# RWKV-7 chunk recurrence: full-width tensor-engine transposes for BT and the output, with a new placement of heads in the Y accumulator

A Trainium2 kernel in Tile, reviewed for correctness before it was run.

## The reference

~~~python
import math
import jax, jax.numpy as jnp
from jax import lax
import numpy as np
D_MODEL = 1024
BATCH = 1
SEQ = 1024
DEPTH = 2
DEC_BATCH = 1
DEC_SEQ = 64
PAST_LEN = 128
CHUNK = 64
N_A = DEPTH // 2
N_B = DEPTH - N_A
RMS_EPS = 1e-5
RW_HEAD = 64
RW_HEADS = D_MODEL // RW_HEAD
D_DECAY_LORA = 64
D_AAA_LORA = 64
D_GATE_LORA = 160
LNX_EPS = 64e-5
HEAD_DIM = 64
N_Q_HEADS = D_MODEL // HEAD_DIM
N_KV_HEADS = 4
GROUP = N_Q_HEADS // N_KV_HEADS
WINDOW = 128
WIN_CHUNKS = WINDOW // CHUNK
ROT_DIM = HEAD_DIM // 4
ROPE_THETA = 500000.0
ATTN_SCALE = 1.0 / math.sqrt(HEAD_DIM)
NEG_INF = -1e30
D_FF = ((8 * D_MODEL // 3 + 255) // 256) * 256
kernel_name = "yoco_rwkv7_swa_sink_stream_step"
def rmsnorm(x, g):
    xf = x.astype(jnp.float32)
    y = xf * lax.rsqrt(jnp.mean(xf * xf, axis=-1, keepdims=True) + RMS_EPS)
    return (y * g.astype(jnp.float32)).astype(x.dtype)
def swiglu(x, w_in, w_out):
    gu = x @ w_in
    return (jax.nn.silu(gu[..., :D_FF]) * gu[..., D_FF:]) @ w_out
def partial_rope(x, pos):
    half = ROT_DIM // 2
    inv = jnp.power(jnp.float32(ROPE_THETA), -jnp.arange(half, dtype=jnp.float32) * (2.0 / ROT_DIM))
    ang = pos.astype(jnp.float32)[:, None] * inv[None, :]
    cos = jnp.cos(ang)[None, :, None, :]
    sin = jnp.sin(ang)[None, :, None, :]
    xr = x[..., :ROT_DIM].astype(jnp.float32)
    x1, x2 = xr[..., :half], xr[..., half:]
    rot = jnp.concatenate([x1 * cos - x2 * sin, x2 * cos + x1 * sin], axis=-1).astype(x.dtype)
    return jnp.concatenate([rot, x[..., ROT_DIM:]], axis=-1)
def rwkv7_time_mix(x, shift_prev, s0, mu, w_rkv, w0, w1, w2, a0, a1, a2, g1, g2,
                   k_k, k_a, r_k, lnx_w, lnx_b, w_o):
    f32 = jnp.float32
    bsz, t_len, _ = x.shape
    x_prev = jnp.concatenate([shift_prev[:, None, :].astype(x.dtype), x[:, :-1]], axis=1)
    xx = x_prev - x
    xr = x + xx * mu[0]
    xw = x + xx * mu[1]
    xk = x + xx * mu[2]
    xv = x + xx * mu[3]
    xa = x + xx * mu[4]
    xg = x + xx * mu[5]
    r = xr @ w_rkv[0]
    k = xk @ w_rkv[1]
    v = xv @ w_rkv[2]
    w_log = -jax.nn.softplus(-(w0 + jnp.tanh(xw @ w1) @ w2)) - 0.5
    decay = jnp.exp(-jnp.exp(w_log.astype(f32)))
    a = jax.nn.sigmoid(a0 + (xa @ a1) @ a2)
    g = jax.nn.sigmoid(xg @ g1) @ g2
    def heads(t):
        return t.astype(f32).reshape(bsz, t_len, RW_HEADS, RW_HEAD)
    kk = heads(k * k_k)
    kk = kk * lax.rsqrt(jnp.maximum(jnp.sum(kk * kk, axis=-1, keepdims=True), 1e-24))
    k = k * (1 + (a - 1) * k_a)
    rh, kh, vh, wh, ah = heads(r), heads(k), heads(v), heads(decay), heads(a)
    a_vec = -kk
    b_vec = kk * ah
    def step(s, inp):
        r_t, w_t, k_t, v_t, a_t, b_t = inp
        sa = jnp.einsum('bhvk,bhk->bhv', s, a_t)
        s = s * w_t[:, :, None, :] + sa[..., None] * b_t[:, :, None, :] + v_t[..., None] * k_t[:, :, None, :]
        return s, jnp.einsum('bhvk,bhk->bhv', s, r_t)
    seq_in = tuple(jnp.swapaxes(t, 0, 1) for t in (rh, wh, kh, vh, a_vec, b_vec))
    s_fin, y = lax.scan(step, s0.astype(f32), seq_in)
    y = jnp.swapaxes(y, 0, 1)
    yc = y - jnp.mean(y, axis=-1, keepdims=True)
    yn = yc * lax.rsqrt(jnp.mean(yc * yc, axis=-1, keepdims=True) + LNX_EPS)
    yn = yn.reshape(bsz, t_len, D_MODEL) * lnx_w.astype(f32) + lnx_b.astype(f32)
    bonus = (jnp.sum(rh * kh * r_k.astype(f32), axis=-1, keepdims=True) * vh).reshape(bsz, t_len, D_MODEL)
    out = ((yn + bonus) * g.astype(f32)).astype(x.dtype) @ w_o
    return out, x[:, -1], s_fin.astype(s0.dtype)
def shared_kv(h, kv_norm, w_kv, b_kv, pos):
    bsz, t_len, _ = h.shape
    kv = rmsnorm(h, kv_norm) @ w_kv + b_kv
    k = kv[..., :N_KV_HEADS * HEAD_DIM].reshape(bsz, t_len, N_KV_HEADS, HEAD_DIM)
    v = kv[..., N_KV_HEADS * HEAD_DIM:].reshape(bsz, t_len, N_KV_HEADS, HEAD_DIM)
    return partial_rope(k, pos), v
def sink_softmax(scores, sinks):
    sk = sinks.astype(jnp.float32)[:, :, None, None]
    m = jnp.maximum(jnp.max(scores, axis=-1, keepdims=True), sk)
    p = jnp.exp(scores - m)
    return p / (jnp.sum(p, axis=-1, keepdims=True) + jnp.exp(sk - m))
def swa_band_attention(q, k, v, sinks):
    bsz, t_len = q.shape[:2]
    n_chunks = t_len // CHUNK
    qc = q.reshape(bsz, n_chunks, CHUNK, N_KV_HEADS, GROUP, HEAD_DIM)
    def band(t):
        tc = t.reshape(bsz, n_chunks, CHUNK, N_KV_HEADS, HEAD_DIM)
        tp = jnp.pad(tc, ((0, 0), (WIN_CHUNKS, 0), (0, 0), (0, 0), (0, 0)))
        return jnp.concatenate([tp[:, j:j + n_chunks] for j in range(WIN_CHUNKS + 1)], axis=2)
    kb, vb = band(k), band(v)
    s = jnp.einsum('bnqhgd,bnkhd->bnhgqk', qc, kb, preferred_element_type=jnp.float32) * ATTN_SCALE
    key_chunk = (jnp.arange(n_chunks)[:, None] - WIN_CHUNKS
                 + jnp.arange((WIN_CHUNKS + 1) * CHUNK)[None, :] // CHUNK)
    valid = key_chunk >= 0
    s = jnp.where(valid[None, :, None, None, None, :], s, NEG_INF)
    p = sink_softmax(s, sinks)
    o = jnp.einsum('bnhgqk,bnkhd->bnqhgd', p.astype(v.dtype), vb)
    return o.reshape(bsz, t_len, N_Q_HEADS * HEAD_DIM)
def swa_cached_attention(q, k_all, v_all, sinks):
    bsz, t_len = q.shape[:2]
    s = jnp.einsum('bqhgd,bkhd->bhgqk', q, k_all, preferred_element_type=jnp.float32) * ATTN_SCALE
    p = sink_softmax(s, sinks)
    o = jnp.einsum('bhgqk,bkhd->bqhgd', p.astype(v_all.dtype), v_all)
    return o.reshape(bsz, t_len, N_Q_HEADS * HEAD_DIM)
def setup_inputs(seed: int = 0) -> dict:
    key = jax.random.key(seed)
    ks = iter(jax.random.split(key, 48))
    nrm = lambda shape, scale: jax.random.normal(next(ks), shape, jnp.float32) * scale
    gain = lambda shape: 1.0 + nrm(shape, 0.02)
    D = D_MODEL
    KVW = N_KV_HEADS * HEAD_DIM
    QW = N_Q_HEADS * HEAD_DIM
    return {
        "x_prompt": nrm((BATCH, SEQ, D), 1.0),
        "x_sample": nrm((DEC_BATCH, DEC_SEQ, D), 1.0),
        "state_wkv": nrm((N_A, DEC_BATCH, RW_HEADS, RW_HEAD, RW_HEAD), 0.5),
        "state_shift": nrm((N_A, DEC_BATCH, D), 1.0),
        "cache_k": nrm((DEC_BATCH, WINDOW, N_KV_HEADS, HEAD_DIM), 1.0),
        "cache_v": nrm((DEC_BATCH, WINDOW, N_KV_HEADS, HEAD_DIM), 1.0),
        "norm_mix": gain((DEPTH, D)),
        "norm_ffn": gain((DEPTH, D)),
        "rw_mu": jax.random.uniform(next(ks), (N_A, 6, D), jnp.float32),
        "rw_w_rkv": nrm((N_A, 3, D, D), D ** -0.5),
        "rw_w0": -1.5 + nrm((N_A, D), 1.0),
        "rw_w1": nrm((N_A, D, D_DECAY_LORA), D ** -0.5),
        "rw_w2": nrm((N_A, D_DECAY_LORA, D), 0.1 * D_DECAY_LORA ** -0.5),
        "rw_a0": nrm((N_A, D), 0.1),
        "rw_a1": nrm((N_A, D, D_AAA_LORA), D ** -0.5),
        "rw_a2": nrm((N_A, D_AAA_LORA, D), 0.5 * D_AAA_LORA ** -0.5),
        "rw_g1": nrm((N_A, D, D_GATE_LORA), D ** -0.5),
        "rw_g2": nrm((N_A, D_GATE_LORA, D), D_GATE_LORA ** -0.5),
        "rw_k_k": 0.85 + nrm((N_A, D), 0.02),
        "rw_k_a": gain((N_A, D)),
        "rw_r_k": nrm((N_A, RW_HEADS, RW_HEAD), 0.1),
        "rw_lnx_w": gain((N_A, D)),
        "rw_lnx_b": nrm((N_A, D), 0.02),
        "rw_w_o": nrm((N_A, D, D), D ** -0.5),
        "kv_norm": gain((D,)),
        "w_kv": nrm((D, 2 * KVW), D ** -0.5),
        "b_kv": nrm((2 * KVW,), 0.02),
        "w_q": nrm((N_B, D, QW), D ** -0.5),
        "b_q": nrm((N_B, QW), 0.02),
        "attn_sinks": nrm((N_B, N_KV_HEADS, GROUP), 1.0),
        "w_o": nrm((N_B, QW, D), QW ** -0.5),
        "b_o": nrm((N_B, D), 0.02),
        "ffn_w_in": nrm((DEPTH, D, 2 * D_FF), D ** -0.5),
        "ffn_w_out": nrm((DEPTH, D_FF, D), D_FF ** -0.5),
        "norm_final": gain((D,)),
    }
def reference(x_prompt, x_sample, state_wkv, state_shift, cache_k, cache_v,
              norm_mix, norm_ffn, rw_mu, rw_w_rkv, rw_w0, rw_w1, rw_w2, rw_a0, rw_a1, rw_a2,
              rw_g1, rw_g2, rw_k_k, rw_k_a, rw_r_k, rw_lnx_w, rw_lnx_b, rw_w_o,
              kv_norm, w_kv, b_kv, w_q, b_q, attn_sinks, w_o, b_o, ffn_w_in, ffn_w_out, norm_final):
    def run(x, pos, shift0, s0, win_k, win_v):
        bsz, t_len, _ = x.shape
        shifts, states = [], []
        k_all = v_all = k_state = v_state = None
        for l in range(DEPTH):
            h = rmsnorm(x, norm_mix[l])
            if l < N_A:
                h, sh, st = rwkv7_time_mix(h, shift0[l], s0[l], rw_mu[l], rw_w_rkv[l], rw_w0[l], rw_w1[l],
                                           rw_w2[l], rw_a0[l], rw_a1[l], rw_a2[l], rw_g1[l], rw_g2[l],
                                           rw_k_k[l], rw_k_a[l], rw_r_k[l], rw_lnx_w[l], rw_lnx_b[l],
                                           rw_w_o[l])
                shifts.append(sh)
                states.append(st)
            else:
                if l == N_A:
                    k_new, v_new = shared_kv(x, kv_norm, w_kv, b_kv, pos)
                    if win_k is None:
                        k_all, v_all = k_new, v_new
                    else:
                        k_all = jnp.concatenate([win_k.astype(k_new.dtype), k_new], axis=1)
                        v_all = jnp.concatenate([win_v.astype(v_new.dtype), v_new], axis=1)
                    k_state, v_state = k_all[:, -WINDOW:], v_all[:, -WINDOW:]
                j = l - N_A
                q = (h @ w_q[j] + b_q[j]).reshape(bsz, t_len, N_Q_HEADS, HEAD_DIM)
                q = partial_rope(q, pos).reshape(bsz, t_len, N_KV_HEADS, GROUP, HEAD_DIM)
                if win_k is None:
                    o = swa_band_attention(q, k_all, v_all, attn_sinks[j])
                else:
                    o = swa_cached_attention(q, k_all, v_all, attn_sinks[j])
                h = o @ w_o[j] + b_o[j]
            x = x + h
            x = x + swiglu(rmsnorm(x, norm_ffn[l]), ffn_w_in[l], ffn_w_out[l])
        return rmsnorm(x, norm_final), jnp.stack(states), jnp.stack(shifts), k_state, v_state
    bp = x_prompt.shape[0]
    pos_p = jnp.arange(x_prompt.shape[1], dtype=jnp.int32)
    pos_s = PAST_LEN + jnp.arange(x_sample.shape[1], dtype=jnp.int32)
    shift_zero = jnp.zeros((N_A, bp, D_MODEL), x_prompt.dtype)
    wkv_zero = jnp.zeros((N_A, bp, RW_HEADS, RW_HEAD, RW_HEAD), x_prompt.dtype)
    y_prompt, wkv_p, shift_p, k_p, v_p = run(x_prompt, pos_p, shift_zero, wkv_zero, None, None)
    y_sample, wkv_s, shift_s, k_s, v_s = run(x_sample, pos_s, state_shift, state_wkv, cache_k, cache_v)
    return (y_prompt, y_sample, wkv_p, shift_p, k_p, v_p, wkv_s, shift_s, k_s, v_s)
_drawn_inputs = setup_inputs
def setup_inputs(seed=0):
    import zlib
    import numpy as np
    out = dict(_drawn_inputs(seed))
    spreads = {}
    factors = {'norm_ffn': 2.966,
     'rw_w1': 6.173,
     'rw_w2': 5.738,
     'rw_k_k': 30.844,
     'rw_lnx_w': 4.653,
     'rw_lnx_b': 4.156,
     'kv_norm': 8.184,
     'b_kv': 8.128,
     'b_q': 8.0,
     'attn_sinks': 64.0,
     'b_o': 16.154,
     'norm_final': 23.221}
    for name, (base, spread) in spreads.items():
        noise = np.random.default_rng([zlib.crc32(name.encode()), seed]).standard_normal(out[name].shape)
        drawn = base * np.exp(spread * noise) if base else spread * noise
        out[name] = __import__('jax').numpy.asarray(drawn.astype(out[name].dtype))
    for name, factor in factors.items():
        out[name] = (out[name] * factor).astype(out[name].dtype)
    return out
~~~

## The kernel before

This version passed the check below.

Parts that the change does not touch are left out, as marked.

~~~python
import math
from collections import deque, namedtuple
from contextlib import ExitStack
import concourse.bass as bass
import concourse.tile as tile
from concourse import mybir
from concourse._compat import with_exitstack
F32 = mybir.dt.float32
F32R = mybir.dt.float32r
AF = mybir.ActivationFunctionType
ALU = mybir.AluOpType
AX = mybir.AxisListType
PSUM = bass.MemoryType.PSUM
DRAM = bass.MemoryType.DRAM
EM05 = math.exp(-0.5)
LNX_EPS = 64e-5
def bc(ap, n):
    return ap.unsqueeze(len(ap.shape)).broadcast_to(list(ap.shape) + [n])
def mid(ap, n):
    return ap.unsqueeze(1).broadcast_to([ap.shape[0], n] + list(ap.shape[1:]))
class Two:
    def __init__(self, tc):
# ... lines 23 to 27 left out
    def __exit__(self, *a):
        self.pe, self.tc.cur_priority = self.tc.cur_priority, self.rest
        return False
class Rwkv:
    def __init__(self, tc, sb, ps, cst, scr):
# ... lines 33 to 35 left out
    def t(self, shape, tag, bufs=1, dt=F32):
        self.n += 1
        return self.sb.tile(shape, dt, name=f"r_{tag}_{self.n}", tag=tag, bufs=bufs)
    def p(self, shape, tag, bufs):
        self.n += 1
        return self.ps.tile(shape, F32, name=f"p_{tag}_{self.n}", tag=tag, bufs=bufs)
    def pp(self):
        return self.p([128, 512], "rp", 2)
    def pc(self):
        return self.p([128, 512], "rc", 2)
    def mm(self, *a, **k):
        with self.two:
            self.nc.tensor.matmul(*a, **k)
    def tr(self, *a):
        with self.two:
            self.nc.tensor.transpose(*a)
    def tmp(self, n=64):
        return self.t([128, 8, 65], "rt", 3)[:, :, :n]
    def start(self):
        nc = self.nc
        self.W = self.sb.tile([128, 8, 64], F32, name="W", tag="W", bufs=1)
        nc.gpsimd.memset(self.W, 0.0)
    def prep(self, ch):
        nc, c = self.nc, self.c
        V, S, G = nc.vector, nc.scalar, nc.gpsimd
# ... lines 61 to 63 left out
        s = self.t([128, 8, 64], "r_s", 2)
        flat = lambda x: x.rearrange("p a b -> p (a b)")
        for x, n in ((s, "s"), (k, "k"), (a, "a"), (r, "r")):
            nc.sync.dma_start(flat(x), self.scr[n][ch])
        kkr, sq = self.tmp(), self.tmp()
        G.tensor_tensor(out=kkr, in0=k, in1=bc(c["k_k"], 64), op=ALU.mult)
        S.activation(sq, kkr, AF.Square)
        pn = self.pp()[0:64, 0:16].rearrange("p (par j) -> p par j", par=2)
        for j in range(8):
            self.mm(pn[:, :, j], lhsT=sq[:, j, :], rhs=c["bd"][:, 0:128:64], start=True, stop=True)
        n4 = self.t([128, 32], "n4")
        for q in range(4):
# ... lines 76 to 81 left out
        IP, P = s, self.tmp(65)
# ... lines 83 to 86 left out
        PC = self.t([128, 8], "PC", 3)
        V.tensor_copy(PC, P[:, :, 63])
        AR = self.t([128, 8, 2, 64], "AR", 3)
        BK = self.t([128, 8, 2, 64], "BK")
        V.tensor_tensor(out=AR[:, :, 1, :], in0=r, in1=P, op=ALU.mult)
        kp = self.t([128, 8, 64], "rkr")
        V.scalar_tensor_tensor(out=kp, in0=a, scalar=-1.0, in1=bc(c["k_a"], 64), op0=ALU.add, op1=ALU.mult)
        V.scalar_tensor_tensor(out=kp, in0=kp, scalar=1.0, in1=k, op0=ALU.add, op1=ALU.mult)
        V.tensor_tensor(out=BK[:, :, 1, :], in0=kp, in1=IP, op=ALU.mult)
        V.tensor_tensor(out=a, in0=a, in1=kkr, op=ALU.mult)
        V.tensor_tensor(out=BK[:, :, 0, :], in0=a, in1=IP, op=ALU.mult)
        V.scalar_tensor_tensor(out=AR[:, :, 0, :], in0=kkr, scalar=-1.0, in1=Pex, op0=ALU.mult, op1=ALU.mult)
        G.tensor_tensor(out=kp, in0=kp, in1=r, op=ALU.mult)
        G.tensor_tensor(out=kp, in0=kp, in1=bc(c["r_k"], 64), op=ALU.mult)
        X = self.t([128, 16, 128], "G", 2)
        flat2 = lambda x: x.rearrange("p a b -> p (a b)")
        for g in range(2):
            ps = [self.pp().rearrange("p (a b) -> p a b", a=4) for _ in range(2)]
            for i in range(4):
                for par in range(2):
                    h = slice(64 * par, 64 * par + 64)
                    self.mm(ps[par][:, i, :], lhsT=flat2(BK[h, 4 * g + i]), rhs=flat2(AR[h, 4 * g + i]), start=True, stop=True)
            for par in range(2):
                V.tensor_tensor(out=X[:, 8 * par + 4 * g:8 * par + 4 * g + 4, :], in0=ps[par], in1=mid(c["mask"], 4), op=ALU.mult)
        vf = self.t([128, 8, 64], "vf", 3)
        nc.sync.dma_start(flat(vf), self.scr["v"][ch])
        pb = self.pp()
        self.mm(pb, lhsT=c["bd"], rhs=flat(kp), start=True, stop=True)
        V.tensor_tensor(out=flat(vf), in0=pb, in1=flat(vf), op=ALU.mult)
        return dict(AR=AR, BK=BK, X=X, PC=PC, vf=vf, nl=nl)
    def prep2(self, d):
        nc = self.nc
        V, S = nc.vector, nc.scalar
        AR, X = d["AR"], d["X"]
        d["W"] = self.inverse(X, d["nl"])
        Xh = X.rearrange("p (par j) t -> p j par t", par=2)
        V.tensor_copy(Xh[0:64, :, 0, 0:64], AR[0:64, :, 0, :])
        S.copy(Xh[0:64, :, 1, 0:64], AR[64:128, :, 0, :])
        flat2 = lambda x: x.rearrange("p a b -> p (a b)")
        BT = d["BT"] = self.t([128, 16, 64], "BT")
        ps = [self.pp().rearrange("p (a b) -> p a b", a=8) for _ in range(2)]
        for i in range(8):
            for par in range(2):
                h = slice(64 * par, 64 * par + 64)
                self.tr(ps[par][:, i, :], flat2(d["BK"][h, i]), self.c["id"][h, h])
        for par in range(2):
            S.copy(BT[:, 8 * par:8 * par + 8, :], ps[par])
    def inverse(self, X, nl):
        nc, c = self.nc, self.c
        V, S, G = nc.vector, nc.scalar, nc.gpsimd
        W = self.W
        Xh = X.rearrange("p (par j) t -> p j par t", par=2)
        st = self.t([128, 1024], "f4", 2)
        for q in range(4):
            d = 32 * (q % 2)
            src = Xh[d:d + 32, :, q // 2, d:d + 32].rearrange("p j t -> p t j").unsqueeze(2).broadcast_to([32, 32, 4, 8])
            S.copy(st[32 * q:32 * q + 32].rearrange("p (t g j) -> p t g j", g=4, j=8), src)
        N12 = self.t([128, 8, 32], "in12")
        S.copy(N12[0:32], Xh[0:32, :, 0, 32:64])
        S.copy(N12[64:96], Xh[0:32, :, 1, 32:64])
        NL = self.t([128, 1024], "f4", 2)
        V.transpose(out=NL, in_=st)
        NL = NL.rearrange("p (a b) -> p a b", a=32)
        V.tensor_tensor(out=NL, in0=NL, in1=mid(nl, 32), op=ALU.mult)
        one = NL.rearrange("p a b -> p (a b)")[:, 32:1024:66]
        ev = NL.rearrange("p (a two) b -> p a two b", two=2)
        Z = self.t([128, 1024], "f4", 2).rearrange("p (h c r b) -> p h c r b", h=2, c=4, r=4)
        tm = Z.rearrange("p h c r b -> p (h c r b)")[:, 0:512].rearrange("p (a b) -> p a b", b=32)
        V.tensor_tensor(out=tm, in0=bc(one, 32), in1=ev[:, :, 0, :], op=ALU.mult)
        V.tensor_tensor(out=ev[:, :, 1, :], in0=ev[:, :, 1, :], in1=tm, op=ALU.add)
        for i in (0, 3):
            V.tensor_tensor(out=Z[:, :, i], in0=c["xl0"].rearrange("p (h a b) -> p h a b", h=2, a=4),
                            in1=nl.unsqueeze(1).unsqueeze(1).broadcast_to([128, 2, 4, 32]), op=ALU.mult)
        for j in range(30, 0, -2):
            a, b = (0, 3) if j % 4 else (3, 0)
            part = [(h, (j // 4 + 1 - h) // 2) for h in range(2) if (j // 4 + 1 - h) // 2 < 4]
            for h, r0 in part:
                n = 4 - r0
                V.tensor_tensor(out=Z[:, h, 1:3, r0:4, 0:j],
                                in0=Z[:, h, a, r0:4, j:j + 2].rearrange("p r c -> p c r").unsqueeze(3).broadcast_to([128, 2, n, j]),
                                in1=NL[:, j:j + 2, 0:j].unsqueeze(2).broadcast_to([128, 2, n, j]), op=ALU.mult)
            for h, r0 in part:
                V.tensor_reduce(out=Z[:, h, b, r0:4, 0:j], in_=Z[:, h, min(a, 1):min(a, 1) + 3, r0:4, 0:j].rearrange("p c r j -> p r j c"),
                                axis=AX.X, op=ALU.add)
        XL = Z[:, :, 0]
        q4 = lambda x: x.rearrange("p h r (q f) -> p h (r q) f", f=4)[:, :, :, 0:2]
        V.tensor_copy(q4(XL), q4(Z[:, :, 3]))
        xe = XL.rearrange("p h r (a two) -> p h r a two", two=2)
# ... lines 175 to 178 left out
        XD, WD, QT = D3[:, 0], D3[:, 1], D3[:, 2]
        for h in range(2):
            XO = Z[:, h, 1].rearrange("p a b -> p (a b)")
            V.transpose(out=XO, in_=XL[:, h].rearrange("p a b -> p (a b)"))
        for h in range(2):
            XO = Z[:, h, 1].rearrange("p a b -> p (a b)").rearrange("p (r g j) -> p j r g", r=4, g=4)
            V.tensor_copy(WD.rearrange("p j (r h g) -> p h j r g", r=4, h=2)[:, h], XO)
        V.transpose(out=XD.rearrange("p a b -> p (a b)"), in_=WD.rearrange("p a b -> p (a b)"))
        for q in range(4):
            f = (q % 2) * 32
            e = V.tensor_copy if q % 2 else S.copy
            e(W[32 * q:32 * q + 32, :, f:f + 32], WD[32 * q:32 * q + 32])
        ps = self.pc()[:, 0:256].rearrange("p (a b) -> p a b", a=8)
        for j in range(8):
            for lo in (0, 64):
                self.mm(ps[lo + 32:lo + 64, j, :], lhsT=N12[lo:lo + 32, j, :], rhs=XD[lo:lo + 32, j, :],
                                 start=True, stop=True)
        S.copy(QT[32:64], ps[32:64])
        V.tensor_copy(QT[96:128], ps[96:128])
        ps = self.pc()[:, 0:256].rearrange("p (a b) -> p a b", a=8)
        for j in range(8):
            for lo in (32, 96):
                self.mm(ps[lo - 32:lo, j, :], lhsT=QT[lo:lo + 32, j, :], rhs=WD[lo:lo + 32, j, :],
                                 start=True, stop=True)
        S.copy(W[0:32, :, 32:64], ps[0:32])
        V.tensor_copy(W[64:96, :, 32:64], ps[64:96])
        return W
    def chain(self, ch, d, M):
        nc = self.nc
        V, S, G = nc.vector, nc.scalar, nc.gpsimd
        sv = self.t([128, 16, 64], "sv")
        nc.sync.dma_start(sv[64:128].rearrange("p a b -> p (a b)"), self.scr["vt"][ch * 64:ch * 64 + 64, :])
        svh = sv.rearrange("p (j par) v -> p j par v", par=2)
        V.tensor_copy(svh[0:64, :, 0, :], M[0:64])
        S.copy(svh[0:64, :, 1, :], M[64:128])
        E = lambda x: x.rearrange("p (a b) -> p a b", a=8)
        Y, U0p = E(self.p([128, 512], "ry", 1)), E(self.pc())
        X, BT, W = d["X"], d["BT"], d["W"]
        heads = [(i, i // 2, slice(64 * (i % 2), 64 * (i % 2) + 64)) for i in range(16)]
        for i, j, h in heads:
            self.mm(U0p[h, j, :], lhsT=X[:, 8 * (i % 2) + j, 0:64], rhs=sv[:, i, :], start=True, stop=True)
        for i, j, h in heads:
            self.mm(Y[h, j, :], lhsT=d["AR"][h, j, 1, :], rhs=M[h, j, :], start=j == 0, stop=False)
        U0 = self.t([128, 8, 64], "yc")
        S.copy(U0, U0p)
        Up = E(self.pc())
        for i, j, h in heads:
            self.mm(Up[h, j, :], lhsT=W[h, j, :], rhs=U0[h, j, :], start=True, stop=True)
        V.tensor_copy(svh[0:64, :, 0, :], Up[0:64])
        S.copy(svh[0:64, :, 1, :], Up[64:128])
        Sp = E(self.pc())
        for i, j, h in heads:
            self.mm(Sp[h, j, :], lhsT=BT[:, 8 * (i % 2) + j, :], rhs=sv[:, i, :], start=True, stop=True)
        for i, j, h in heads:
            self.mm(Y[h, j, :], lhsT=X[:, 8 * (i % 2) + j, 64:128], rhs=sv[:, i, :], start=False, stop=j == 7)
        Mn = self.t([128, 8, 64], "M", 2)
        V.tensor_tensor(out=Mn, in0=Sp, in1=M, op=ALU.add)
        V.tensor_tensor(out=Mn, in0=Mn, in1=bc(d["PC"], 64), op=ALU.mult)
        return Mn, Y
    def post(self, ch, d, Y):
        nc, c = self.nc, self.c
        V, S, G = nc.vector, nc.scalar, nc.gpsimd
        flat = lambda x: x.rearrange("p a b -> p (a b)")
        vf, g = d["vf"], self.t([128, 8, 64], "g")
        nc.sync.dma_start(flat(g), self.scr["g"][ch])
        G.tensor_tensor(out=vf, in0=vf, in1=bc(c["lnx_b"], 64), op=ALU.add)
        G.tensor_tensor(out=vf, in0=vf, in1=g, op=ALU.mult)
        G.tensor_tensor(out=g, in0=g, in1=bc(c["lnx_w"], 64), op=ALU.mult)
        sm = self.t([128, 4, 8], "sm", 2)
        V.tensor_reduce(out=sm[:, 0, :], in_=Y, axis=AX.X, op=ALU.add)
        V.tensor_scalar(out=sm[:, 0, :], in0=sm[:, 0, :], scalar1=-1.0 / 64, scalar2=None, op0=ALU.mult)
        yc = self.t([128, 8, 64], "yc")
        V.tensor_tensor(out=yc, in0=Y, in1=bc(sm[:, 0, :], 64), op=ALU.add)
        S.activation(Y, yc, AF.Square)
        V.tensor_reduce(out=sm[:, 1, :], in_=Y, axis=AX.X, op=ALU.add)
        V.tensor_scalar(out=sm[:, 2, :], in0=sm[:, 1, :], scalar1=1.0 / 64, scalar2=LNX_EPS, op0=ALU.mult, op1=ALU.add)
        G.tensor_tensor(out=sm[:, 3, :], in0=sm[:, 2, :], in1=c["power"], op=ALU.pow)
        G.tensor_tensor(out=yc, in0=yc, in1=bc(sm[:, 3, :], 64), op=ALU.mult)
        for j in range(8):
            self.tr(Y[0:64, j, :], yc[0:64, j, :], c["id"][0:64, 0:64])
            self.mm(Y[64:128, j, :], lhsT=yc[64:128, j, :], rhs=c["id"][64:128, 64:128], start=True, stop=True)
        V.tensor_tensor(out=g, in0=Y, in1=g, op=ALU.mult)
        V.tensor_tensor(out=vf, in0=g, in1=vf, op=ALU.add)
        nc.sync.dma_start(self.scr["z"][ch], flat(vf))
LOW = (2.5, 4.5)
D, T_P, T_S, NCH = 1024, 1024, 64, 17
NF = 22
RMS_EPS = 1e-5
TA, TB, TBJ = 512, 576, 580
SOFF = 516
SCALE = 0.125
VEC = ("norm_mix0 norm_mix1 norm_ffn0 norm_ffn1 kv_norm norm_final mu0 mu1 mu2 mu3 mu4 mu5 "
       "a0 k_k k_a r_k lnx_w lnx_b b_q b_o shift b_kv sinks").split()
RING, EXTRA, EARLY = 11, 4, 13
Pair = namedtuple("Pair", "tag hi lo")
class Dense:
    def __init__(self, tc, sb, ps, c):
        self.tc, self.nc, self.sb, self.ps, self.c = tc, tc.nc, sb, ps, c
        self.n = self.turn = 0
        self.more = self.esb = None
        self.mixed = []
        self.spare, self.early = deque("x" * RING), deque()
    def t(self, shape, tag, bufs, dt=F32, sb=None):
        self.n += 1
        return (sb or self.sb).tile(shape, dt, name=f"{tag}_{self.n}", tag=tag, bufs=bufs)
    def st(self, w=584):
        return self.t([128, w], "st", 4)
    def tmp(self):
        return self.t([128, 580], "es", 4, sb=self.esb) if self.esb else self.st()
    def hx(self):
        return self.t([128, 584], "hx", 8)
    def bank(self):
        self.n += 1
        return self.ps.tile([128, 512], F32, name=f"dp_{self.n}", tag="dp", bufs=3)
    def raw(self):
        return self.t([128, 512], "wr", 3)
    def weight(self, src, rows=128, raw=None):
        return [self.piece(src[:, o:min(o + 512, src.shape[1])], rows, raw) for o in range(0, src.shape[1], 512)]
    def piece(self, src, rows=128, raw=None):
        nc = self.nc
# ... lines 299 to 307 left out
    def part(w, o, n):
        h, l = w[o // 512]
        o %= 512
        return h[:, o:o + n], l[:, o:o + n]
    def pair(self, late=False):
        t = (self.early if self.early and not (late and self.spare) else self.spare).popleft()
        pool, bufs = {"x": (self.sb, RING), "m": (self.more, EXTRA), "e": (self.esb, EARLY)}[t]
        return Pair(t, *[self.t([128, 580], t + n, bufs, F32R, pool) for n in "hl"])
# ... lines 316 to 321 left out
    def split(self, x, rows=128, eng=None, late=False):
        T = x.shape[1] if len(x.shape) == 2 else x.shape[1] * x.shape[2]
# ... lines 324 to 329 left out
        return p
    def mm(self, ps, parts):
        last = len(parts) - 1
        for i, (wh, wl, xh, xl) in enumerate(parts):
            self.nc.tensor.matmul(ps, lhsT=wh, rhs=xh, start=i == 0, stop=False)
            self.nc.tensor.matmul(ps, lhsT=wh, rhs=xl, start=False, stop=False)
            self.nc.tensor.matmul(ps, lhsT=wl, rhs=xh, start=False, stop=i == last)
    def full(self, src, xs, groups, evac):
        w = self.weight(src)
        for off, n in groups:
            ps = self.bank()[:, :n]
            self.mm(ps, [(*self.part(w, k * 128, 128), x.hi[:, off:off + n], x.lo[:, off:off + n]) for k, x in enumerate(xs)])
            evac(off, n, ps)
    def first(self, ws, xs, groups, evac):
        (off, n), = groups
        ps = [self.bank()[:, :n] for _ in ws]
        for k, x in enumerate(xs):
            for w, p in zip(ws, ps):
                (wh, wl), xh, xl = self.part(w, k * 128, 128), x.hi[:, off:off + n], x.lo[:, off:off + n]
                self.nc.tensor.matmul(p, lhsT=wh, rhs=xh, start=k == 0, stop=False)
                self.nc.tensor.matmul(p, lhsT=wl, rhs=xh, start=False, stop=False)
                self.nc.tensor.matmul(p, lhsT=wh, rhs=xl, start=False, stop=k == 7)
        for j, p in enumerate(ps):
            evac(j, off, n, p)
    def low(self, src, M, tag):
        nc, w = self.nc, self.t([128, 8, 2, M], tag, 1, F32R, self.esb)
        n = min(8, 512 // M)
        for k in range(0, 8, n):
            x, q = self.raw()[:, :n * M], slice(k, k + n)
            nc.sync.dma_start(x, src[:, k * M:k * M + n * M])
            x = x.rearrange("p (k m) -> p k m", m=M)
# ... lines 361 to 363 left out
    def low_banks(self, tag, groups):
        self.n += len(groups)
        return [self.ps.tile([128, 512], F32, name=f"lp_{self.n}_{i}", tag=tag, bufs=2) for i in range(len(groups))]
    def low_step(self, ps, w, k, x, groups):
        M = w.shape[3]
# ... lines 369 to 372 left out
        for (o, n), p in zip(groups, ps):
            for i, (a, b, y) in enumerate(parts):
                self.nc.tensor.matmul(p[:b - a, :n], lhsT=wk[:, a:b], rhs=y[:, o:o + n],
                                      start=k == 0 and i == 0, stop=k == 7 and i == len(parts) - 1)
    def low_sum(self, p, M, n):
        t = (self.t([128, 290], "ls", 2, sb=self.esb) if n <= 290 else self.tmp())[:M, :n]
# ... lines 379 to 381 left out
    def behind(self, i, before):
        info = mybir.DependencyInfo(mybir.DependencyClass.Sync, mybir.DependencyReason.DATA)
        self.tc.add_manual_dep(i.ins, before.ins.name, info, reason="order")
# ... lines 385 to 388 left out
class Norm:
    def __init__(self, dn, T, fast=False):
        self.dn, self.T, self.fast, self.k = dn, T, fast, 0
        self.blocks = [(b, o, min(128, T - o)) for b, o in enumerate(range(0, T, 128))]
    def add(self, x):
        dn, T, nc, k = self.dn, self.T, self.dn.nc, self.k
# ... lines 395 to 403 left out
    def finish(self):
# ... lines 405 to 407 left out
        for b, o, n in self.blocks:
            nc.tensor.matmul(ps[:n, b:b + 1], lhsT=self.acc[:, o:o + n], rhs=c["ones"][:, 0:1], start=True, stop=True)
        out = self.rs = dn.t([128, 584], "rstd", 1)
        full = T // 128
        for r, q in ((128, slice(0, full)), (T % 128, slice(full, full + 1))):
            if r and q.stop > q.start:
                nc.scalar.activation(rn[:r, q], ps[:r, q], AF.Sqrt, scale=1.0 / D, bias=c["eps_r"][:r])
                nc.vector.reciprocal(out=rn[:r, q], in_=rn[:r, q])
        dgs = dn.t([128, 584], "lo", 2)
        f, r = 128 * full, T % 128
        nc.vector.tensor_tensor(out=dgs[:, :f].rearrange("p (b q) -> p b q", q=128), in0=mid(c["id"], full), in1=bc(rn[:, 0:full], 128), op=ALU.mult)
        if r:
            nc.vector.tensor_scalar(out=dgs[:r, f:T], in0=c["id"][:r, :r], scalar1=rn[:r, full:full + 1], scalar2=None, op0=ALU.mult)
        yield
        for g, w, n in ((0, f, 128), (f, r, r)):
            if w:
                p = dn.bank()
                nc.tensor.matmul(p[:, :w], lhsT=c["ones"][:n, :], rhs=dgs[:n, g:g + w], start=True, stop=True)
                nc.scalar.copy(out[:, g:g + w], p[:, :w])
def go(job, *sides):
# ... lines 428 to 433 left out
def several(n, gen):
    while True:
        for _ in range(n):
            if next(gen, gen) is gen:
# ... lines 438 to 440 left out
def tile_stream_step(ctx: ExitStack, tc: tile.TileContext, I, O):
    nc = tc.nc
    V, S, G = nc.vector, nc.scalar, nc.gpsimd
    cp = ctx.enter_context(tc.tile_pool(name="const", bufs=1))
    sb = ctx.enter_context(tc.tile_pool(name="dense", bufs=1))
    ps = ctx.enter_context(tc.tile_pool(name="psum", bufs=1, space=PSUM))
    dp = ctx.enter_context(tc.tile_pool(name="scratch", bufs=1, space=DRAM))
# ... lines 448 to 461 left out
    def const(n):
        c[n] = cp.tile(list(I[n].shape), F32, name="c_" + n, tag=n)
        nc.sync.dma_start(c[n], I[n])
    for n, w, x in (("eps_r", 1, RMS_EPS), ("power", 8, -0.5)):
        c[n] = cp.tile([128, w], F32, name=n, tag=n)
        G.memset(c[n], x)
    S.activation(cp.tile([128, 1], F32, name="warm", tag="warm"), c["eps_r"], AF.Sqrt)
    hA = load("A")
    const("id")
    vecs = cp.tile([128, 8 * len(VEC)], F32, name="vecs", tag="vecs")
    nc.sync.dma_start(vecs, I["vecs"])
    vec = {n: vecs[:, 8 * i:8 * i + 8] for i, n in enumerate(VEC)}
    c.update({n: vec[n] for n in ("k_k", "k_a", "r_k", "lnx_w", "lnx_b")})
    c["ones"] = cp.tile([128, 128], F32, name="ones", tag="ones")
    G.memset(c["ones"], 1.0)
    mu1 = cp.tile([128, 48], F32, name="mu1", tag="mu1")
    i0 = 8 * VEC.index("mu0")
    V.tensor_scalar(out=mu1, in0=vecs[:, i0:i0 + 48], scalar1=-1.0, scalar2=1.0, op0=ALU.mult, op1=ALU.add)
    scr = {n: dp.tile([NCH, 128, 512], F32, name="s_" + n, tag="s_" + n) for n in ("r", "k", "a", "g", "v", "z", "s")}
    scr["vt"] = dp.tile([NCH * 64, D], F32, name="s_vt", tag="s_vt")
    hlast = cp.tile([128, 8], F32, name="hlast", tag="hlast")
    shout = cp.tile([128, 2, 8], F32, name="shout", tag="shout")
# ... lines 484 to 489 left out
    def inputs(half, hs):
# ... lines 491 to 493 left out
        T = TA if half == "A" else TBJ
        norm = Norm(dn, T, fast=half == "A")
        pool = (3, 5, 7) if half == "A" else ()
        for j, h in enumerate(hs):
            norm.add(h[:, 1:T + 1])
            if half == "B":
# ... lines 500 to 505 left out
        yield
        for j, h in enumerate(hs):
            if j in pool:
                G.tensor_tensor(out=h[:, 1:T + 1], in0=h[:, 1:T + 1], in1=rs[:, :T], op=ALU.mult)
            else:
                i = V.scalar_tensor_tensor(out=h[:, 1:T + 1], in0=h[:, 1:T + 1], scalar=vec["norm_mix0"][:, j:j + 1], in1=rs[:, :T],
                                           op0=ALU.mult, op1=ALU.mult)
                if half == "A" and j:
                    dn.behind(i, dn.mixed[j - 1])
            if half == "A":
# ... lines 516 to 526 left out
    def mix(hs, m, T, xs, late):
        for j, h in enumerate(hs):
            x = dn.tmp()[:, :T]
            S.activation(x, h[:, 1:T + 1], AF.Identity, scale=mu1[:, 8 * m + j:8 * m + j + 1])
# ... lines 531 to 535 left out
    def streamed(hs, half, name, step):
        for k, _ in enumerate(mixes(half, hs, name)):
            yield
            step(k, xs[half + name][k])
            dn.free(xs[half + name][k])
    def decay(half, hs):
        T, groups = mixed[half]
        c0 = halves[half][2]
        ps = dn.low_banks("rp", groups)
        yield from streamed(hs, half, "w", lambda k, x: dn.low_step(ps, low["w1"], k, x, groups))
        y = dn.pair(late=half == "B")
        for (o, n), p in zip(groups, ps):
            x, q = dn.low_sum(p, 64, n), slice(o, o + n)
            S.activation(x, x, AF.Tanh)
            dn.stack(y.hi, x, q)
# ... lines 551 to 553 left out
        def summed(hh, ch, n, sg):
            acc, out = dn.bank(), dn.st()
            for j in range(4):
                nc.tensor.matmul(acc[:, j * n:j * n + n], lhsT=sg[:n, j * 128:j * 128 + 128], rhs=c["tri"][:n, :n], start=True, stop=True)
            copy_out[half](out[:, :4 * n].rearrange("p (c j t) -> p c j t", j=4, t=64), acc[:, :4 * n].rearrange("p (j c t) -> p c j t", j=4, t=64))
            nc.sync.dma_start(scr["s"][ch:ch + n // 64, :, hh * 256:hh * 256 + 256].rearrange("c p f -> p c f"),
# ... lines 560 to 564 left out
        for hh in range(2):
# ... lines 566 to 572 left out
            V.tensor_tensor(out=wb[96:97], in0=x[64:65], in1=wb[64:65], op=ALU.subtract)
            for b, (o, ch, n) in enumerate(blocks):
                p, sg = dn.bank(), dn.st()
                nc.tensor.matmul(p[:n, :], lhsT=y.hi[:, o:o + n], rhs=wa, start=True, stop=False)
                nc.tensor.matmul(p[:n, :], lhsT=y.lo[:97, o:o + n], rhs=wb[:97], start=False, stop=True)
                S.activation(sg[:n, :512], p[:n, :], AF.Sigmoid)
                if old:
# ... lines 580 to 585 left out
    def rate(half, hs, two):
        T, groups = mixed[half]
        ps = dn.low_banks("rc", groups)
        yield from streamed(hs, half, "a", lambda k, x: dn.low_step(ps, low["a1"], k, x, groups))
        two.append(dn.pair(late=half == "B"))
        y = two[0].hi
        for (o, n), p in zip(groups, ps):
            dn.stack(y, dn.low_sum(p, 64, n), slice(o, o + n))
        yield
        for j in range(8):
            if j % 2 == 0:
# ... lines 597 to 600 left out
                V.tensor_tensor(out=wb[:64], in0=x, in1=wa[:64], op=ALU.subtract)
            stg, m = dn.st(), slice(j % 2 * 128, j % 2 * 128 + 128)
            for o, n in groups:
                p = dn.bank()[:, :n]
                nc.tensor.matmul(p, lhsT=wa[:, m], rhs=y[:, o:o + n], start=True, stop=False)
                nc.tensor.matmul(p, lhsT=wb[:64, m], rhs=y[:64, o:o + n], start=False, stop=True)
                S.activation(stg[:, o:o + n], p, AF.Sigmoid, bias=vec["a0"][:, j:j + 1])
            put("a", half, j, stg)
            yield
    def gate(half, hs, two):
# ... lines 611 to 617 left out
        for (o, n), a, b in zip(groups, pa, pb):
            S.activation(sga[:, o:o + n], a[:, :n], AF.Sigmoid)
            x = dn.low_sum(b, 32, n)
            S.activation(x, x, AF.Sigmoid)
            dn.stack(gb, x, slice(o, o + n))
            S.copy(gb[64:96, o:o + n], x)
        ga = dn.split(sga[:, :T], late=half == "B")
        yield
        for j in range(8):
            if j % 2 == 0:
                x, wa, wb = dn.raw(), *(dn.t([128, 512], t, 6, F32R) for t in ("wh", "wl"))
                a, b = slice(0, 256), slice(256, 512)
                nc.sync.dma_start(x[:, a], I["g2a"][:, j * 128:j * 128 + 256])
                nc.sync.dma_start(x[:32, b], I["g2b"][:, j * 128:j * 128 + 256])
# ... lines 632 to 637 left out
            for o, n in groups:
                p, q = dn.bank()[:, :n], slice(o, o + n)
                nc.tensor.matmul(p, lhsT=wa[:96, 256 + m:256 + m + 128], rhs=gb[:96, q], start=True, stop=False)
                nc.tensor.matmul(p, lhsT=wa[:, m:m + 128], rhs=ga.hi[:, q], start=False, stop=False)
                nc.tensor.matmul(p, lhsT=wa[:, m:m + 128], rhs=ga.lo[:, q], start=False, stop=False)
                nc.tensor.matmul(p, lhsT=wb[:, m:m + 128], rhs=ga.hi[:, q], start=False, stop=True)
                copy_out[half](stg[:, o:o + n], p)
            put("g", half, j, stg)
            yield
        dn.free(ga, *two)
    def rkv(half, name, xs, ws=()):
        T, groups = mixed[half]
        tok0 = halves[half][2] * 64
        def tokens(j, stg):
            p = dn.bank()
            for b in range(4):
                nc.tensor.transpose(p[:, b * 128:b * 128 + 128], stg[:, b * 128:b * 128 + 128], c["id"])
            vt = dn.st()
            copy_out[half](vt[:, :512], p)
            nc.sync.dma_start(scr["vt"][tok0:tok0 + 512, j * 128:j * 128 + 128].rearrange("(b t) f -> t b f", t=128),
                              vt[:, :512].rearrange("t (b f) -> t b f", f=128))
            if half == "B":
                p = dn.bank()
                nc.tensor.transpose(p[:64, :128], stg[:, SOFF:SOFF + 64], c["id"])
                vt = dn.st()
                copy_out[half](vt[:64, :128], p[:64, :128])
# ... lines 664 to 666 left out
        if ws:
            dn.first(ws, xs, groups, lambda j, o, n, p: S.copy(early[j][:, o:o + n], p))
        for j in range(8):
            if j < len(early):
                stg = early[j]
            else:
                stg = dn.st()
                dn.full(w[j], xs, groups, lambda o, n, p: copy_out[half](stg[:, o:o + n], p))
            put(name, half, j, stg)
            if name == "v":
# ... lines 677 to 717 left out
    def mix_out(half, xs, norm):
        T, groups, c0 = halves[half]
        for j, x in enumerate(norm.x):
            dn.full(I["rwo"][j], xs, groups,
                    lambda o, n, p: V.tensor_tensor(out=x[:, o:o + n], in0=p, in1=x[:, o:o + n], op=ALU.add))
            norm.add(x)
            if j == 7:
                dn.free(*xs)
            yield
    def fresh(half, x, fast=False):
        n = Norm(dn, halves[half][0], fast)
        n.x, n.rs = x, None
        return n
    def normed(norm, gain, xs):
        T = norm.T
# ... lines 733 to 741 left out
    class Ffn:
# ... lines 743 to 745 left out
        def up(self, f):
            xs = self.xs
            a, t = dn.pair(), {}
            for half in range(2):
                w = dn.weight(I["ffn_in"][self.l, f, half])
                for o, n in self.groups:
                    q = slice(o, o + n)
                    p = dn.bank()[:, :n]
                    dn.mm(p, [(*dn.part(w, k * 128, 128), x.hi[:, q], x.lo[:, q]) for k, x in enumerate(xs)])
                    if half == 0:
                        t[o] = dn.st()[:, :n]
# ... lines 757 to 764 left out
        def down(self, f, groups=None, after=None):
            acts = [self.acts.pop(f + i) for i in range(2)]
            ws = [[], []]
            for gs in groups or [self.groups]:
                for m in range(8):
                    if m % 4 == 0 and len(ws[1]) < 2:
                        for i in range(2):
                            ws[i].append(dn.piece(I["ffn_out"][self.l, f + i][:, m * 128:m * 128 + 512]))
                    for o, n in gs:
                        q = slice(o, o + n)
                        p = dn.bank()[:, :n]
                        dn.mm(p, [(*dn.part(w, m * 128, 128), a.hi[:, q], a.lo[:, q]) for w, a in zip(ws, acts)])
                        V.tensor_tensor(out=self.x[m][:, q], in0=p, in1=self.x[m][:, q], op=ALU.add)
                    if after:
                        after(m, gs)
                    if m == 7 and gs[-1] == self.groups[-1]:
                        dn.free(*acts)
                    yield
        def main(self):
            for f in range(NF):
                self.up(f)
                if f % 2 == 0 and 0 < f <= NF - 2 * self.keep:
                    all(self.down(f - 2))
                yield
# ... lines 789 to 807 left out
    dn.esb = ectx.enter_context(tc.tile_pool(name="early", bufs=1, side="right"))
    dn.early.extend("e" * EARLY)
    xs = {h + n: [] for h in "AB" for n in "vwagrk"}
    mixes = lambda half, hs, n, late=False: mix(hs, "rwkvag".index(n), halves_mixed[half], xs[half + n], late)
    first = inputs("A", hA)
    next(first)
# ... lines 814 to 833 left out
    rsb = rctx.enter_context(tc.tile_pool(name="rwkv", bufs=1, side="right"))
# ... lines 835 to 837 left out
    M = rw.t([128, 8, 64], "M", 2)
    G.memset(M, 0.0)
    def recur(chunks, M, base, low):
# ... lines 841 to 843 left out
        for i, ch in enumerate(chunks):
# ... lines 845 to 849 left out
            M, Y = rw.chain(ch, d, M)
# ... lines 851 to 857 left out
    M = recur(range(8), M, 1, LOW[0])
# ... lines 859 to 867 left out
    M = recur(range(8, 16), M, 3, LOW[1])
    nc.sync.dma_start(O["wkv_p"], M.rearrange("p a b -> p (a b)"))
    M = rw.t([128, 8, 64], "M", 2)
    nc.sync.dma_start(M.rearrange("p a b -> p (a b)"), I["s0"])
    M = recur([16], M, 3.5, LOW[1] + 0.4)
# ... lines 873 to 879 left out
    F = Ffn("A", 0, xA, x0)
    all(F.main())
    rctx.close()
    asb = ctx.enter_context(tc.tile_pool(name="attn", bufs=1, side="right"))
    A = Attention(tc, asb, ps, c, dn, vec, I, O)
# ... lines 885 to 903 left out
    F = Ffn("B", 0, xB, x0)
# ... lines 905 to 921 left out
    F = Ffn("A", 1, xA, x0, keep=2)
# ... lines 923 to 931 left out
    F = Ffn("B", 1, xB, x0)
# ... lines 933 to 939 left out
class Attention:
    def __init__(self, tc, sb, ps, c, dn, vec, I, O):
        self.tc, self.nc, self.sb, self.ps, self.c, self.dn, self.vec, self.I, self.O = tc, tc.nc, sb, ps, c, dn, vec, I, O
        nc = self.nc
        t = lambda shape, n: sb.tile(shape, F32, name=n, tag=n, bufs=1)
# ... lines 945 to 951 left out
    def t(self, shape, tag, bufs):
        self.n += 1
        return self.sb.tile(shape, F32, name=f"a_{tag}_{self.n}", tag=tag, bufs=bufs)
# ... lines 955 to 1018 left out
    def chunk(self, half, i, q):
        nc, dn, c = self.nc, self.dn, self.c
        V, S, G = nc.vector, nc.scalar, nc.gpsimd
# ... lines 1022 to 1031 left out
        for m in range(2):
            sc = []
            mx = self.t([128, 6, 4], "mx", 2)
            for par in range(2):
                self.n += 1
                p = self.ps.tile([128, 512], F32, name=f"sc_{self.n}", tag="rc", bufs=2)[:, :2 * nk].rearrange("p (a k) -> p a k", a=2)
# ... lines 1038 to 1049 left out
            P = []
# ... lines 1051 to 1061 left out
            po = self.ps.tile([128, 512], F32, name=f"po_{self.n}", tag="ry", bufs=1)[:, :256]
            for par in range(2):
# ... lines 1064 to 1068 left out
                pt = self.ps.tile([128, 512], F32, name=f"pt_{self.n}", tag="rp", bufs=2).rearrange("p (s g q) -> p s g q", s=2, g=2)
# ... lines 1070 to 1138 left out
def _constants():
# ... lines 1140 to 1144 left out
    mask = np.tile(np.concatenate([exc, inc], 1), (2, 1))
# ... lines 1146 to 1160 left out
_OUT = {"yA": (128, 8, 512), "yB": (128, 8, 576), "wkv_p": (128, 512), "wkv_s": (128, 512), "shift_p": (128, 8), "shift_s": (128, 8),
# ... lines 1162 to 1173 left out
def kernel(**inputs):
# ... lines 1175 to 1179 left out
    I = {n: nc.dram_tensor("in_" + n, x.shape, mybir.dt.from_np(x.dtype), kind="ExternalInput").ap() for n, x in arrays.items()}
    O = {n: nc.dram_tensor("out_" + n, s, F32, kind="ExternalOutput").ap() for n, s in _OUT.items()}
# ... lines 1182 to 1186 left out
~~~

## The change

The change cuts the number of small tensor-engine instructions in the chunked RWKV-7 recurrence. `prep2` now transposes both heads of a pair in one 128×128 transpose, and `BT` is kept in plain head order. `chain` places each head's Y block so that two neighbouring head pairs form a 128×128 square. `post` can then return to channel layout with four full transposes instead of sixteen 64×64 operations, and the first Y matmuls alternate over diagonal array tiles.

~~~diff
--- before.py
+++ after.py
@@ -123,15 +123,13 @@
         V.tensor_copy(Xh[0:64, :, 0, 0:64], AR[0:64, :, 0, :])
         S.copy(Xh[0:64, :, 1, 0:64], AR[64:128, :, 0, :])
         flat2 = lambda x: x.rearrange("p a b -> p (a b)")
         BT = d["BT"] = self.t([128, 16, 64], "BT")
-        ps = [self.pp().rearrange("p (a b) -> p a b", a=8) for _ in range(2)]
-        for i in range(8):
-            for par in range(2):
-                h = slice(64 * par, 64 * par + 64)
-                self.tr(ps[par][:, i, :], flat2(d["BK"][h, i]), self.c["id"][h, h])
-        for par in range(2):
-            S.copy(BT[:, 8 * par:8 * par + 8, :], ps[par])
+        for g in range(2):
+            ps = self.pp()
+            for i in range(4):
+                self.tr(ps[:, 128 * i:128 * i + 128], flat2(d["BK"][:, 4 * g + i]), self.c["id"])
+            S.copy(flat2(BT[:, 8 * g:8 * g + 8, :]), ps)
     def inverse(self, X, nl):
         nc, c = self.nc, self.c
         V, S, G = nc.vector, nc.scalar, nc.gpsimd
         W = self.W
@@ -216,10 +214,13 @@
         X, BT, W = d["X"], d["BT"], d["W"]
         heads = [(i, i // 2, slice(64 * (i % 2), 64 * (i % 2) + 64)) for i in range(16)]
         for i, j, h in heads:
             self.mm(U0p[h, j, :], lhsT=X[:, 8 * (i % 2) + j, 0:64], rhs=sv[:, i, :], start=True, stop=True)
-        for i, j, h in heads:
-            self.mm(Y[h, j, :], lhsT=d["AR"][h, j, 1, :], rhs=M[h, j, :], start=j == 0, stop=False)
+        out = lambda j, par: Y[64 * (j % 2):64 * (j % 2) + 64, j // 2 * 2 + par, :]
+        for q in range(0, 8, 2):
+            for n, (j, par) in enumerate(((q, 0), (q + 1, 1), (q + 1, 0), (q, 1))):
+                h = slice(64 * par, 64 * par + 64)
+                self.mm(out(j, par), lhsT=d["AR"][h, j, 1, :], rhs=M[h, j, :], start=q == 0 and n < 2, stop=False)
         U0 = self.t([128, 8, 64], "yc")
         S.copy(U0, U0p)
         Up = E(self.pc())
         for i, j, h in heads:
@@ -227,11 +228,12 @@
         V.tensor_copy(svh[0:64, :, 0, :], Up[0:64])
         S.copy(svh[0:64, :, 1, :], Up[64:128])
         Sp = E(self.pc())
         for i, j, h in heads:
-            self.mm(Sp[h, j, :], lhsT=BT[:, 8 * (i % 2) + j, :], rhs=sv[:, i, :], start=True, stop=True)
-        for i, j, h in heads:
-            self.mm(Y[h, j, :], lhsT=X[:, 8 * (i % 2) + j, 64:128], rhs=sv[:, i, :], start=False, stop=j == 7)
+            self.mm(Sp[h, j, :], lhsT=BT[:, i, :], rhs=sv[:, i, :], start=True, stop=True)
+        for q in range(0, 8, 2):
+            for j, par in ((q, 0), (q + 1, 0), (q, 1), (q + 1, 1)):
+                self.mm(out(j, par), lhsT=X[:, 8 * par + j, 64:128], rhs=sv[:, 2 * j + par, :], start=False, stop=q == 6 and par == 1)
         Mn = self.t([128, 8, 64], "M", 2)
         V.tensor_tensor(out=Mn, in0=Sp, in1=M, op=ALU.add)
         V.tensor_tensor(out=Mn, in0=Mn, in1=bc(d["PC"], 64), op=ALU.mult)
         return Mn, Y
@@ -253,11 +255,10 @@
         V.tensor_reduce(out=sm[:, 1, :], in_=Y, axis=AX.X, op=ALU.add)
         V.tensor_scalar(out=sm[:, 2, :], in0=sm[:, 1, :], scalar1=1.0 / 64, scalar2=LNX_EPS, op0=ALU.mult, op1=ALU.add)
         G.tensor_tensor(out=sm[:, 3, :], in0=sm[:, 2, :], in1=c["power"], op=ALU.pow)
         G.tensor_tensor(out=yc, in0=yc, in1=bc(sm[:, 3, :], 64), op=ALU.mult)
-        for j in range(8):
-            self.tr(Y[0:64, j, :], yc[0:64, j, :], c["id"][0:64, 0:64])
-            self.mm(Y[64:128, j, :], lhsT=yc[64:128, j, :], rhs=c["id"][64:128, 64:128], start=True, stop=True)
+        for q in range(0, 8, 2):
+            self.tr(flat(Y[:, q:q + 2, :]), flat(yc[:, q:q + 2, :]), c["id"])
         V.tensor_tensor(out=g, in0=Y, in1=g, op=ALU.mult)
         V.tensor_tensor(out=vf, in0=g, in1=vf, op=ALU.add)
         nc.sync.dma_start(self.scr["z"][ch], flat(vf))
 LOW = (2.5, 4.5)
~~~

## The check

The check is the build for the chip, then a run in the instruction-level simulator with its race detector on. The run must end, and the outputs must be finite and agree with the reference within bounds. The ways it can end:

A. it passes
B. a data race: two accesses to the same memory (SBUF, PSUM or DRAM) that nothing orders, a PSUM bank conflict among them
C. a semaphore race: a wait that different increments can meet, or an increment or clear that is not ordered with a wait and can change what the wait sees
D. deadlock or hang: instructions wait on each other for ever, whether the build finds the cycle, the simulator stops, or the run times out
E. NaN or inf turns up in an output or on the way
F. wrong values: finite, but they differ from the reference by more than the check allows
G. a read of memory that was never written or still holds another tile's data, or an access out of bounds
H. the build refuses the kernel: no space, an operand or instruction that the hardware rules do not allow, or a check of the builder such as low-precision accumulation
I. the chip stops the program with an error

## The review, before the run

**BT layout: safe.** `flat2(d["BK"][:, 4 * g + i])` is [(par, c), (B/K, t)]. Its transpose fills columns 128i + 64par + c. Copied to `BT[:, 8 * g:8 * g + 8, :]`, the slot is 8g + 2i + par = 2j + par, which is head `i` in `lhsT=BT[:, i, :]`. Each `pp()` bank gets four 128-column writes, exactly 512 fp32. One bank per `g` from a two-slot tag is no tighter than before.

**Y layout: safe.** `out(j, par)` is partition half j%2, column slot (j//2)*2 + par. The 16 heads cover 2×8 slots once each. Both passes use the same function, and `X[:, 8 * par + j]` with `sv[:, 2 * j + par]` names the same head as before. In `post` the reductions run over v inside a slot, so the statistics stay per head and token. Transposing `yc[:, q:q+2, :]` takes row (j%2, t), column (par, v) to row (par, v), column 64j + t. That is the layout of `g` and `vf`.

**Written-bits: safe in program order.** (0,0) starts on partitions 0–63 and (1,1) on 64–127. Each start clears the whole 2 KiB bank on its own quadrants before any other block there is written. The other 14 blocks find clear bits and overwrite; the second pass adds. The last writes, (6,1) and (7,1), carry `stop` on both halves.

**Reuse, reads and numerics: safe.** `Y`, `yc`, `BT` and the `rp` slots remain ordinary Tile tiles, so cross-engine order is generated. All of `BT` and `Y` is written before it is read. Operand starts are 0 or 64, and fp32 128×128 transposes with `c["id"]` already occur in `tokens`. No semaphore is written by hand.

**Row tiles in one bank: not closed.** In the first Y pass the contraction is K=64, so the row tile is 64·par. The column tile is now 64·(j%2). Previously both were 64·par, so each quadrant of Y received writes from only one row tile in this pass.

For each `q` the order is now:
- (q,0): row 0, column 0
- (q+1,1): row 64, column 64
- (q+1,0): row 0, column 64
- (q,1): row 64, column 0

The second and third are neighbours. They come from different row tiles and both write Y's bank on partitions 64–127, in slots q+1 and q. The fourth and the next trip's first do the same on partitions 0–63. Each writes 64 fp32 columns.

The Trainium skill's PSUM page says different row tiles may not access one bank at once and that software must synchronise them. It reports a collision for two such TensorE writes into one bank and quadrant, with an error from 4 columns upwards. Its TensorE page says row-tiled matmuls overlap, about 4 ns apart. In-order start and completion therefore does not separate their writes, and disjoint columns do not help.

No line puts a completion wait between these matmuls. `self.mm` only adjusts priority, and both instructions sit on one engine. Tile's bank tracking may count program order as enough.

The rest of the shown code keeps row tiles apart: the Gram products use `ps[par]`, the old BT transposes used `ps[par]`, the inverse and `Up` give each quadrant one row tile, and attention allocates a score bank per `par`. This is the first shown place that breaks that pattern. The second Y pass has K=128 and no such problem.

The least trusted place is the loop over `((q, 0), (q + 1, 1), (q + 1, 0), (q, 1))`. If the simulator treats PE writes as serial, or Tile inserts the wait, the version passes, since the algebra is right. If the race detector models row-tile overlap, it stops at the first chunk with a PSUM bank conflict. A safe form would give each `par` its own bank or order the row-tile change by completion.

Chances: A 39%, B 49%, C 1%, D 1%, E 1%, F 4%, G 1%, H 3%, I 1%.

Forecast: B.

## The result

The version failed with a data race.

~~~text
PsumBankConflict: PSUM bank conflict (core 0): PE WRITE(p_ry_55_2823) and the earlier PE WRITE(p_ry_55_2823) both use PSUM bank 7, partitions 64-95, and nothing orders them: the earlier instruction is PE instruction #1045 and engine PE is only synchronized with PE instructions through #1028. PSUM collision: two Tensor Engine matmuls from different row tiles (stationary operands at SBUF partitions 64 and 0, tiling mode 64x64) write the same PSUM bank quadrant (partitions 64-127 and 64-127) without ordering. The PE array runs different row tiles of one tiling mode concurrently; on trn2 this is NRT error 1004 (PSUM_COLLISION) at 4 or more fp32 columns per matmul and silently wrong sums at 1-2 columns. Order the two with a semaphore wait, or put them on different banks. (neuron-cc's scheduler fences such pairs, in a pass concourse does not run; Tile serializes the accesses to each PSUM bank.)
Prior Instruction I-2842 :  PE Matmult out=[dt.float32@p_ry_55_2823_set+32832:[[512, 64], [1, 64]]] in=[dt.float32@r_M_1_2525_set+32832:[[512, 64], [1, 64]], dt.float32@r_AR_13_2562_set+65728:[[1024, 64], [1, 64]]] start_tensor_calc=True stop_tensor_calc=False tile_size=(64, 64) tile_position=(64, 64) 
Current Instruction I-2843 :  PE Matmult out=[dt.float32@p_ry_55_2823_set+32768:[[512, 64], [1, 64]]] in=[dt.float32@r_M_1_2525_set+64:[[512, 64], [1, 64]], dt.float32@r_AR_13_2562_set+192:[[1024, 64], [1, 64]]] start_tensor_calc=False stop_tensor_calc=False tile_size=(64, 64) tile_position=(0, 64) 
~~~

## The repair

A later version passed the same check. Against the failing version:

~~~diff
--- before.py
+++ after.py
@@ -39,19 +39,19 @@
     def p(self, shape, tag, bufs):
         self.n += 1
         return self.ps.tile(shape, F32, name=f"p_{tag}_{self.n}", tag=tag, bufs=bufs)
     def pp(self):
         return self.p([128, 512], "rp", 2)
     def pc(self):
         return self.p([128, 512], "rc", 2)
     def mm(self, *a, **k):
         with self.two:
-            self.nc.tensor.matmul(*a, **k)
+            return self.nc.tensor.matmul(*a, **k)
     def tr(self, *a):
         with self.two:
             self.nc.tensor.transpose(*a)
     def tmp(self, n=64):
         return self.t([128, 8, 65], "rt", 3)[:, :, :n]
     def start(self):
         nc = self.nc
         self.W = self.sb.tile([128, 8, 64], F32, name="W", tag="W", bufs=1)
         nc.gpsimd.memset(self.W, 0.0)
@@ -210,32 +210,37 @@
         V.tensor_copy(svh[0:64, :, 0, :], M[0:64])
         S.copy(svh[0:64, :, 1, :], M[64:128])
         E = lambda x: x.rearrange("p (a b) -> p a b", a=8)
         Y, U0p = E(self.p([128, 512], "ry", 1)), E(self.pc())
         X, BT, W = d["X"], d["BT"], d["W"]
         heads = [(i, i // 2, slice(64 * (i % 2), 64 * (i % 2) + 64)) for i in range(16)]
         for i, j, h in heads:
             self.mm(U0p[h, j, :], lhsT=X[:, 8 * (i % 2) + j, 0:64], rhs=sv[:, i, :], start=True, stop=True)
         out = lambda j, par: Y[64 * (j % 2):64 * (j % 2) + 64, j // 2 * 2 + par, :]
-        for q in range(0, 8, 2):
-            for n, (j, par) in enumerate(((q, 0), (q + 1, 1), (q + 1, 0), (q, 1))):
-                h = slice(64 * par, 64 * par + 64)
-                self.mm(out(j, par), lhsT=d["AR"][h, j, 1, :], rhs=M[h, j, :], start=q == 0 and n < 2, stop=False)
+        def seen(par):
+            h = slice(64 * par, 64 * par + 64)
+            return [self.mm(out(j, par), lhsT=d["AR"][h, j, 1, :], rhs=M[h, j, :], start=par == 0 and j < 2, stop=False) for j in range(8)]
+        even = seen(0)
+        by = G.memset(self.t([1, 1], "by", 2), 0.0)
         U0 = self.t([128, 8, 64], "yc")
         S.copy(U0, U0p)
         Up = E(self.pc())
         for i, j, h in heads:
             self.mm(Up[h, j, :], lhsT=W[h, j, :], rhs=U0[h, j, :], start=True, stop=True)
         V.tensor_copy(svh[0:64, :, 0, :], Up[0:64])
         S.copy(svh[0:64, :, 1, :], Up[64:128])
         Sp = E(self.pc())
         for i, j, h in heads:
             self.mm(Sp[h, j, :], lhsT=BT[:, i, :], rhs=sv[:, i, :], start=True, stop=True)
+        odd = seen(1)
+        for i, first in ((by, even[-1]), (odd[0], by)):
+            info = mybir.DependencyInfo(mybir.DependencyClass.Sync, mybir.DependencyReason.DATA)
+            self.tc.add_manual_dep(i.ins, first.ins.name, info, reason="rows")
         for q in range(0, 8, 2):
             for j, par in ((q, 0), (q + 1, 0), (q, 1), (q + 1, 1)):
                 self.mm(out(j, par), lhsT=X[:, 8 * par + j, 64:128], rhs=sv[:, 2 * j + par, :], start=False, stop=q == 6 and par == 1)
         Mn = self.t([128, 8, 64], "M", 2)
         V.tensor_tensor(out=Mn, in0=Sp, in1=M, op=ALU.add)
         V.tensor_tensor(out=Mn, in0=Mn, in1=bc(d["PC"], 64), op=ALU.mult)
         return Mn, Y
     def post(self, ch, d, Y):
         nc, c = self.nc, self.c
~~~

## Which parts matter

Each of these was run through the same check:

- only the part of the repair at lines 48 to 48 (from `self.nc.tensor.matmul(*a, **k)`) of the failing version: failed with a data race, as before
- only the part of the repair at lines 219 to 222 (from `for q in range(0, 8, 2):`) of the failing version: gave wrong values ("output 0 (1, 1024, 1024): relative error 7.001e-01 (under 2e-2 is asked for); farthest at (0, 832, 427): -33.344974517822266 for 75.95623779296875 / output 1 (1, 64, 1024): relative error 4.808e-01 (under 2e-2 is asked for); farthest at (0, 4, 175): -62.848148345947266 for 33.01322555541992 / output 2 (1, 1, 16, 64, 64): relative error 7.213e-06 (under 2e-2 is asked for); farthest at (0, 0, 5, 20, 44): -5.394180774688721 for -5.3942437171936035")
- the repair without its part at lines 233 to 233 (from `for q in range(0, 8, 2):`) of the failing version: gave wrong values ("output 0 (1, 1024, 1024): relative error 7.001e-01 (under 2e-2 is asked for); farthest at (0, 832, 427): -33.344974517822266 for 75.95623779296875 / output 1 (1, 64, 1024): relative error 4.808e-01 (under 2e-2 is asked for); farthest at (0, 4, 175): -62.848148345947266 for 33.01322555541992 / output 2 (1, 1, 16, 64, 64): relative error 7.213e-06 (under 2e-2 is asked for); farthest at (0, 0, 5, 20, 44): -5.394180774688721 for -5.3942437171936035")

## Why

The fault is in the first Y pass of `chain`: `for n, (j, par) in enumerate(((q, 0), (q + 1, 1), (q + 1, 0), (q, 1))):`. Each matmul contracts 64 partitions, `lhsT=d["AR"][h, j, 1, :]`, so its row tile is 64·par. The new `out` puts the result on partitions 64·(j%2), so the column tile no longer follows the row tile. All sixteen blocks lie in one bank.

The addresses in the message identify the pair. A Y row holds 512 elements.
- The earlier output is at 32832 = 64·512 + 64: partition 64, slot 1. That is `out(1, 1)`, tile position (64, 64), with start set.
- The later output is at 32768 = 64·512: partition 64, slot 0. That is `out(1, 0)`, tile position (0, 64), without start.

They are the second and third matmuls of the trip q = 0. The operand `r_M_1` is the first `M`, so this is the first call of `chain`. Both write bank 7 on partitions 64–127, from row tiles 64 and 0.

The earlier instruction is PE #1045, and PE was synchronized with itself only through #1028. Nothing but program order stood between them. Disjoint slots do not help, because the conflict is per bank and quadrant. Counting on, each half receives eight writes whose row tile alternates, so there are seven changes per half; the check stops at the first.

Before the change, `Y[h, j, :]` used the same `h` for rows and columns, so each quadrant saw one row tile in this pass.

The repair keeps the new layout and splits the pass by row tile. `even = seen(0)` issues all eight par 0 matmuls, and `odd = seen(1)` issues the par 1 ones after Sp. Two Sync dependencies run from `even[-1]` to the GpSimd memset `by`, and from `by` to `odd[0]`. PE must therefore wait for another engine that has waited for the last even matmul. Matmuls complete in program order, so the last one covers all eight as long as they are emitted in the order written. This is a real completion order, not a silenced check.

The other repair lines serve this. `return self.nc.tensor.matmul(*a, **k)` only supplies the handles, and alone it failed as before. `start=par == 0 and j < 2` follows the new order: (0,0) and (1,0) now come first on their halves.

Taking only the part at 219 to 222 leaves out `odd = seen(1)`. The race vanished and values became wrong, as they must: the par 1 heads lose their AR·M term. Output 2, the state, does not depend on Y and is within the bound at 7.213e-06. The repair without the part at 233 gave the same numbers, for the same reason. These runs place the race in the mixed row tiles of this pass. The full-width transposes, the new `BT` order and the K=128 pass remained in them and raised no conflict.

No run had `odd = seen(1)` without the manual dependencies. Sp already waits, through `svh`, on copies of `Up`. If the even matmuls are scheduled before `Up`, that chain may already order the two groups; the explicit edges put `even[-1]` before `odd[0]` whatever the schedule. Whether a direct PE-to-PE dependency would produce a wait, and whether one bank per `par` would pass, was also not run.

## On a chip

It would do harm on a chip: the Trainium skill's PSUM page reports that two TensorE writes from different row tiles of one tiling mode into one bank and quadrant raise error 1004 at four or more fp32 columns, and each matmul here writes 64. This rests on that page and on the tool message, which says the same; this kernel was not run on a chip.

## The review in hindsight

The review was right in letter, place and mechanism. The deciding step was to write out (row tile, column tile) for the four matmuls of one trip: "The second and third are neighbours. They come from different row tiles and both write Y's bank on partitions 64–127". That is exactly the pair the tool names. It also noticed that the old code kept row and column tile equal, and that in-order start and completion does not count as ordering here.

It left open whether Tile would insert a wait between two matmuls of one engine and whether the simulator treats PE writes as serial, and gave a pass 39%. The code could not close this: it shows no dependency through another engine between the two, but not what the framework emits. The run settled it, with no wait there. Of the two forms it proposed, the repair is the second, ordering the row-tile change by completion. The first, a bank per `par`, would have to take a bank from another use: the shown PSUM tags `rp`, `rc`, `ry` and `dp` already hold 2 + 2 + 1 + 3, all eight. No flaw in the review's argument shows.

## What to carry to other kernels

When a change moves where a matmul with a contraction below 128 writes, list row tile (start partition of the operands) and column tile (start partition of the output) for every instruction on that bank. If one bank and quadrant receives writes from two row tiles of one tiling mode, program order on the tensor engine is not enough, and disjoint columns do not help. Group the matmuls by row tile, put a completion wait where the row tile changes, and check that `start` sits on the matmul that now comes first on each quadrant; the run shows that the framework did not add that wait between these matmuls on the same engine.
